# A change to a kernel

A Trainium2 kernel in raw Bass. Each change is traced through the code before it is run; then its result is given, and at the end why.

## The inputs

From the reference program:

~~~python
D_MODEL = 1024
BATCH = 1
SEQ = 512
DEPTH = 1
N_BRANCH = 4
MIX_WIDTH = D_MODEL // N_BRANCH
EPS = 1e-6
Q_BLOCK = 128
A_HEAD_DIM = 64
A_HEADS = MIX_WIDTH // A_HEAD_DIM
IDX_HEADS = 8
IDX_DIM = 32
TOPK_MAX = 256
POOL_WINDOWS = (2, 4, 8, 16)
POOL_GROUPS = len(POOL_WINDOWS)
POOL_GROUP_DIM = MIX_WIDTH // POOL_GROUPS
GMLP_CHUNK = 128
GMLP_GROUPS = 4
GMLP_GROUP_DIM = MIX_WIDTH // GMLP_GROUPS
SB_HEAD_DIM = 64
SB_HEADS = MIX_WIDTH // SB_HEAD_DIM
D_FF = ((8 * D_MODEL + 3 * 256 - 1) // (3 * 256)) * 256
SPLIT_SIZES = (
    MIX_WIDTH, MIX_WIDTH, MIX_WIDTH,
    IDX_HEADS * IDX_DIM,
    IDX_DIM,
    IDX_HEADS,
    MIX_WIDTH,
    MIX_WIDTH, MIX_WIDTH,
    MIX_WIDTH, MIX_WIDTH, MIX_WIDTH,
    N_BRANCH * D_MODEL,
)
D_IN = sum(SPLIT_SIZES)
kernel_name = "hybrid_gated_dsa_pool_gmlp_stickbreak"
_drawn_inputs = setup_inputs
def setup_inputs(seed: int = 0) -> dict:
    key = jax.random.key(seed)
    ks = jax.random.split(key, 17)
    f32 = jnp.float32
    def nrm(k, shape, s):
        return jax.random.normal(k, shape, f32) * s
    return {
        "x": nrm(ks[0], (BATCH, SEQ, D_MODEL), 1.0),
        "mix_norm": 1.0 + nrm(ks[1], (DEPTH, D_MODEL), 0.05),
        "w_in": nrm(ks[2], (DEPTH, D_MODEL, D_IN), D_MODEL ** -0.5),
        "attn_q_norm": 1.0 + nrm(ks[3], (DEPTH, A_HEAD_DIM), 0.05),
        "attn_k_norm": 1.0 + nrm(ks[4], (DEPTH, A_HEAD_DIM), 0.05),
        "pool_w": nrm(ks[5], (DEPTH, POOL_GROUPS, POOL_GROUP_DIM, POOL_GROUP_DIM), POOL_GROUP_DIM ** -0.5),
        "pool_scale": 1.0 + nrm(ks[6], (DEPTH, MIX_WIDTH), 0.05),
        "gmlp_norm": 1.0 + nrm(ks[7], (DEPTH, MIX_WIDTH), 0.05),
        "gmlp_w_s": nrm(ks[8], (DEPTH, GMLP_GROUPS, GMLP_CHUNK, GMLP_CHUNK), GMLP_CHUNK ** -0.5),
        "gmlp_b": 1.0 + nrm(ks[9], (DEPTH, GMLP_GROUPS, GMLP_CHUNK), 0.1),
        "w_branch": nrm(ks[10], (DEPTH, N_BRANCH, MIX_WIDTH, D_MODEL), MIX_WIDTH ** -0.5),
        "w_out": nrm(ks[11], (DEPTH, D_MODEL, D_MODEL), D_MODEL ** -0.5),
        "ffn_norm": 1.0 + nrm(ks[12], (DEPTH, D_MODEL), 0.05),
        "w_ffn_gate": nrm(ks[13], (DEPTH, D_MODEL, D_FF), D_MODEL ** -0.5),
        "w_ffn_up": nrm(ks[14], (DEPTH, D_MODEL, D_FF), D_MODEL ** -0.5),
        "w_ffn_down": nrm(ks[15], (DEPTH, D_FF, D_MODEL), D_FF ** -0.5),
    }
def setup_inputs(seed=0):
    import zlib
    import numpy as np
    out = dict(_drawn_inputs(seed))
    spreads = {}
    factors = {'attn_q_norm': 8.0,
     'attn_k_norm': 8.0,
     'gmlp_norm': 5.109,
     'pool_scale': 3.996,
     'gmlp_b': 2.821,
     'ffn_norm': 3.755}
    for name, (base, spread) in spreads.items():
        noise = np.random.default_rng([zlib.crc32(name.encode()), seed]).standard_normal(out[name].shape)
        drawn = base * np.exp(spread * noise) if base else spread * noise
        out[name] = __import__('jax').numpy.asarray(drawn.astype(out[name].dtype))
    for name, factor in factors.items():
        out[name] = (out[name] * factor).astype(out[name].dtype)
    return out
~~~

## The kernel

This version passes the check below. Parts that the changes do not touch are left out, as marked.

~~~python
from contextlib import ExitStack
import concourse.bass as bass
from concourse import mybir
ALU = mybir.AluOpType
ACT = mybir.ActivationFunctionType
AX = mybir.AxisListType
F32 = mybir.dt.float32
F32R = mybir.dt.float32r
BF16 = mybir.dt.bfloat16
P = 128
EPS = 1e-6
TOPK = 128
POOL_WINDOWS = (2, 4, 8, 16)
PAD = POOL_WINDOWS[-1]
HEADS = 4
HEAD_DIM = 64
IDX_HEADS = 8
IDX_DIM = 32
OUTSIDE = -3.0e38
TAKEN = -3.4e38
BETWEEN = -3.2e38
MASKED = -1.0e30
def hybrid_layer(nc, x, mix_norm, w_in, attn_q_norm, attn_k_norm, pool_w, pool_scale, gmlp_norm,
                 gmlp_w_s, gmlp_b, w_branch, w_out, ffn_norm, w_ffn_gate, w_ffn_up, w_ffn_down, out):
    _, SEQ, D = x.shape
    N_BRANCH, MIX = w_branch.shape[1:3]
    D_FF = w_ffn_gate.shape[2]
    TT = SEQ // P
    KT = D // P
    FT = D_FF // P
    MT = MIX // P
    CW = 256
    CT = CW // P
    CHUNK = KT * CW
    HALF = D // 2
    KC = CHUNK // HALF
    SCALE = float(HEAD_DIM) ** -0.5
    assert SEQ == 512 and D == 1024 and MIX == 256 and TT * P == SEQ
    widths = [MIX, MIX, MIX, IDX_HEADS * IDX_DIM, IDX_DIM, IDX_HEADS, MIX, MIX, MIX, MIX, MIX, MIX]
    names = ["aq", "ak", "av", "iq", "ik", "iw", "pin", "gu", "gv", "sq", "sk", "sv"]
    col = {n: sum(widths[:i]) for i, n in enumerate(names)}
    col["gl"] = sum(widths)
    def in_cols(w, c0, n=CW):
        return w[0, :, c0:c0 + n].rearrange("(k p) c -> p k c", p=P)
    chunks = []
    chunks.append(("rows", in_cols(w_in, col["ik"], P), KT, P, "ik"))
    chunks.append(("rows", in_cols(w_in, col["iq"]), KT, CW, "iq"))
    for n in ("aq", "ak", "av", "gv"):
        chunks.append(("toks", in_cols(w_in, col[n]), KT, CW, n))
    for n in ("gu", "pin", "sq", "sk"):
        chunks.append(("rows", in_cols(w_in, col[n]), KT, CW, n))
    chunks.append(("toks", in_cols(w_in, col["sv"]), KT, CW, "sv"))
    BRANCHES = (2, 1, 3, 0)
    O_SET = (0, 1, 2, 0)
# ... lines 55 to 58 left out
    def acc_chunks(w, k0, nk, group):
        for half in range(2):
            for k in range(0, nk, KC):
                kn = min(KC, nk - k)
                src = w[0, (k0 + k) * P:(k0 + k + kn) * P, half * HALF:(half + 1) * HALF]
                chunks.append(("acc", src.rearrange("(k p) d -> p k d", p=P), kn, HALF,
                               (group + half, k, k == 0, k + kn == nk)))
    acc_chunks(w_out, 0, KT, 0)
    MIXER_CHUNKS = len(chunks)
    PROJ_AT = [c for c in range(MIXER_CHUNKS) if chunks[c][0] == "proj"]
    PAIRS = [(D_FF // CW + 1) // 2, D_FF // CW // 2]
    FF_PART = CT * PAIRS[0]
# ... lines 71 to 78 left out
    NC = len(chunks)
    fill_at, f = [], 0
    for kind, _, _, cols, _ in chunks:
# ... lines 82 to 84 left out
    with ExitStack() as ctx:
        top = [(nc.sbuf_base + 63) // 64 * 64]
        def place(name, shape, dt=F32, at=None):
            size = 4
            for n in shape[1:]:
                size *= n
            if at is None:
                at = top[0]
                top[0] += (size + 63) // 64 * 64
            return nc.alloc_sbuf_tensor_at(name, shape, dt, offset=at)
        def sem(name):
            return ctx.enter_context(nc.semaphore(name))
        KB = 1024
        NORMS = 2 * TT * HEADS + TT
# ... lines 99 to 120 left out
        PW = PAD + SEQ
# ... lines 122 to 157 left out
        tri_r = place("tri_r", [P, P], F32R)
        one_r = place("one_r", [P, P], F32R)
        causal = place("causal", [P, SEQ])
        vrow = place("vrow", [2 * KT + 6, P])
        vcol = place("vcol", [P, 2 * KT + 6])
        ws = place("ws", [P, 4, P], at=S0 + 12 * KB)
        wsT = place("wsT", [P, 4, P])
        gb = place("gb", [P, MT, P])
        pw = place("pw", [P, MT, HEAD_DIM])
        iw = place("iw", [P, TT, IDX_HEADS])
        ramp = place("ramp", [P, MT, PAD])
        window = place("window", [P, MT])
        inv_window = place("inv_window", [P, MT])
        stat = place("stat", [P, NORMS])
        root = place("root", [P, NORMS])
        rstd = place("rstd", [P, NORMS])
        newton = place("newton", [P, NORMS])
        sums = place("sums", [P, 2 * TT])
        bn = place("bn", [P, TT, 6])
        mv = place("mv", [P, TT, 2])
        best = place("best", [P, 8])
        top_logit = place("top_logit", [P, HEADS])
        neg_top = place("neg_top", [P, HEADS])
        total = place("total", [P, HEADS])
        inv_total = place("inv_total", [P, HEADS])
        assert top[0] <= nc.sbuf_usable_end, (top[0], nc.sbuf_usable_end)
        MIXN, FFNN, PSC, GMN, QN, KN = 0, KT, 2 * KT, 2 * KT + 2, 2 * KT + 4, 2 * KT + 5
        bank = [ctx.enter_context(nc.psum_tensor(f"bank{i}", [P, 512], F32)) for i in range(8)]
        def acc_bank(a):
            return bank[2 + a % 6]
        names = """raw0 raw1 hi_ready lo_ready acc_chunks filled taken0 taken1
            x0 x1s x2 x3 vec_in ws_in gb_in pw_in gain_in x_back const_made corr_made tril_made
            squares_summed var_ready root_ready dve_step pool_step act_step
            rstd_ready h_scaled h_last_scaled h_turned h_hi_ready h_lo_ready vec_turned ws_ready ws_turned
            iw_turned iw_ready ik_hi_ready iq_hi_ready iq_stacked idx_filled relu_ready signs_ready q_hi_ready k_hi_ready stacks_ready relu_used
            qk_scaled qk_turned qk_evac
            v_normed mix_filled mixed_ready windows_summed pooled_ready pool_filled
            o_hi_ready o_lo_ready sb_filled softplus_ready stick_ready stick_hi_ready stick_lo_ready tail_filled beta_ready sb_out
            bias_ready logits_filled biased_ready neg_top_ready prob_summed prob_ready prob_turned
            probT_ready attn_out proj_added mg_hi_ready mg_lo_ready
            acc_filled x1_taken h2_scaled h2_turned h2_hi_ready h2_lo_ready
            a_hi_ready a_lo_ready stored""".split()
        S = {n: sem(n) for n in names}
        taken = [S["taken0"], S["taken1"]]
        raw_ready = [S["raw0"], S["raw1"]]
        x_ready = [S["x0"], S["x1s"], S["x2"], S["x3"]]
        hi_ready, lo_ready, filled = S["hi_ready"], S["lo_ready"], S["filled"]
        block = ctx.enter_context(nc.Block())
        O_DONE = (2, 4, 8, 10)
        D_SLOT, A_SLOT = 10, 16
        IDX_SLOT = 2
        def split_early(c):
            return IDX_SLOT <= c - 2 < IDX_SLOT + 3
        def wait_taken(eng, f):
            eng.wait_ge(taken[f % 2], f // 2 + 1)
        def wait_chunk_taken(eng, c):
            for f in range(max(fill_at[c + 1] - 2, fill_at[c]), fill_at[c + 1]):
                wait_taken(eng, f)
        def wait_used(eng, c):
            kind, _, _, _, what = chunks[c]
            if kind != "acc":
                eng.wait_ge(filled, fill_at[c + 1])
            elif what[3]:
                eng.wait_ge(S["acc_filled"], TT * (what[0] + 1))
            else:
                eng.wait_ge(S["acc_chunks"], sum(k[0] == "acc" and not k[4][3] for k in chunks[:c + 1]))
        @block.sync
        def _(sp):
            for t in range(TT):
                sp.dma_start(x_sb[:, t, :], x[0, t * P:(t + 1) * P, :]).then_inc(x_ready[t], 16)
            def load(c):
                _, src, nk, cols, _ = chunks[c]
                if c >= 2:
                    sp.wait_ge(lo_ready, c - 1)
                dst = raw[:, c % 2, 0:nk * cols].rearrange("p (k c) -> p k c", c=cols)
                sp.dma_start(dst, src).then_inc(raw_ready[c % 2], 16)
            load(0)
            sp.dma_start(vrow[0:KT, :], mix_norm[0].rearrange("(k p) -> k p", p=P)).then_inc(S["vec_in"], 16)
            sp.dma_start(vrow[KT:2 * KT, :], ffn_norm[0].rearrange("(k p) -> k p", p=P)).then_inc(S["vec_in"], 16)
            sp.dma_start(vrow[PSC:PSC + 2, :], pool_scale[0].rearrange("(k p) -> k p", p=P)).then_inc(S["vec_in"], 16)
            sp.dma_start(vrow[GMN:GMN + 2, :], gmlp_norm[0].rearrange("(k p) -> k p", p=P)).then_inc(S["vec_in"], 16)
            for r, g in ((QN, attn_q_norm), (KN, attn_k_norm)):
                for j in range(2):
                    sp.dma_start(vrow[r:r + 1, j * HEAD_DIM:(j + 1) * HEAD_DIM], g).then_inc(S["vec_in"], 16)
            for c in range(1, MIXER_CHUNKS):
                load(c)
                if c == 4:
                    wait_chunk_taken(sp, 1)
                    for block_, part in enumerate((iq_hi, iq_lo, iq_hi)):
                        for q in range(4):
                            sp.dma_start(iq_stack[32 * block_:32 * block_ + 32, q::4, :].bitcast(F32),
                                         part[32 * q:32 * q + 32, :, :].bitcast(F32))\
                                .then_inc(S["iq_stacked"], 16)
                if c == 26:
                    sp.wait_ge(S["o_lo_ready"], O_DONE[2])
                    sp.wait_ge(S["logits_filled"], HEADS * TT)
                    sp.dma_start(x_sb[:, :, :], x[0].rearrange("(t p) d -> p t d", p=P)).then_inc(S["x_back"], 16)
            sp.wait_ge(S["mg_lo_ready"], KT)
            sp.dma_start(ffn_gain[:, :], ffn_norm[0:1, :].broadcast_to([P, D])).then_inc(S["gain_in"], 16)
            for part, pairs in enumerate(PAIRS):
                at = part_at[part]
                with sp.Fori(0, pairs) as i:
                    for s, w in enumerate((w_ffn_gate, w_ffn_up)):
                        sp.wait_ge(lo_ready, 2 * i + (at + s - 1))
                        src = w[0][:, bass.ds((i + part * PAIRS[0]) * CW, CW)].rearrange("(k p) c -> p k c", p=P)
# ... lines 263 to 275 left out
            def link(ins):
                steps[0] += 1
                ins.then_inc(S["pool_step"], 1)
                pool.wait_ge(S["pool_step"], steps[0])
# ... lines 280 to 329 left out
        def _(act):
            nact = nc.scalar
            steps = [0]
            def link(ins):
                steps[0] += 1
                ins.then_inc(S["act_step"], 1)
                act.wait_ge(S["act_step"], steps[0])
            def split(c):
                n = chunks[c][2] * chunks[c][3]
                act.wait_ge(raw_ready[c % 2], 16 * (c // 2 + 1))
                if c >= 2:
                    wait_used(act, c - 2)
                nact.activation(w_hi[:, c % 2, 0:n], raw[:, c % 2, 0:n], ACT.Copy).then_inc(hi_ready, 1)
            roots = [0]
            def take_root(at):
                roots[0] += 1
                act.wait_ge(S["var_ready"], roots[0])
                nact.activation(root[:, at], stat[:, at], ACT.Sqrt).then_inc(S["root_ready"], 1)
# ... lines 348 to 362 left out
            def stack_high(queries, src, heads, scale):
                for x in range(2):
                    own = slice(64 * x, 64 * x + 64)
                    for rows in (slice(0, 64), slice(64, 128)) if queries else (own,):
                        ins = nact.activation((q_stack if queries else k_stack)[rows, heads(x), :], src[own], ACT.Copy,
                                              scale=scale)
                ins.then_inc(S["q_hi_ready" if queries else "k_hi_ready"], 1)
            def evac(c):
                kind, _, _, _, what = chunks[c]
                for f in range(fill_at[c], fill_at[c + 1]):
# ... lines 373 to 395 left out
                    elif what == "pin":
                        ins = nact.activation(pin[:, j, PAD:PW], wide, ACT.Copy)
                    elif what in ("sq", "sk"):
                        stack_high(what == "sq", b, lambda x: 2 * j + x, SCALE if what == "sq" else 1.0)
                        continue
                    elif what == "sv":
# ... lines 402 to 410 left out
            def indexer(b):
                for h in range(IDX_HEADS):
                    n = IDX_HEADS * (b - 1) + h
                    act.wait_ge(S["idx_filled"], n + 1)
                    if n >= 4:
                        act.wait_ge(S["relu_used"], n - 3)
                    w = P * (b + 1)
                    nact.activation(relu[:, n % 4, 0:w], bank[2 + n % 4][:, 0:w], ACT.Relu).then_inc(S["relu_ready"], 1)
            def turned_qk(which):
                for pair in range(2):
                    i = 2 * which + pair
                    act.wait_ge(S["qk_turned"], i + 1)
                    v = (QN, KN)[which]
                    nact.activation((qT, kT)[which][:, pair, :], bank[2 + 2 * which + pair][:, :], ACT.Copy,
                                    scale=vcol[:, v:v + 1]).then_inc(S["qk_evac"], 1)
            def softplus(h):
                if h == 0:
                    act.wait_ge(S["relu_used"], 3 * IDX_HEADS)
                act.wait_ge(S["sb_filled"], h + 1)
                if h >= 1:
                    act.wait_ge(S["tail_filled"], h)
                for i, (a, z) in enumerate(((0, 512), (512, 1024), (1024, 1280))):
                    last = nact.activation(stick_buf[:, a:z], bank[2 + 3 * (h % 2) + i][:, 0:z - a], ACT.Abs)
                link(last)
                link(nact.activation(stick_buf[:, :], stick_buf[:, :], ACT.Exp, scale=-1.0))
                nact.activation(stick_buf[:, :], stick_buf[:, :], ACT.Ln, bias=1.0).then_inc(S["softplus_ready"], 1)
            def stick_high(h):
                for i, (a, z) in enumerate(((0, 512), (512, 1024), (1024, 1280))):
                    act.wait_ge(S["stick_ready"], 3 * h + i + 1)
                    nact.activation(stick_hi[:, a:z], stick_buf[:, a:z], ACT.Copy).then_inc(S["stick_hi_ready"], 1)
            def breaking(h):
                act.wait_ge(S["tail_filled"], h + 1)
                if h >= 1:
                    act.wait_ge(S["sb_out"], h)
                for i, (a, z) in enumerate(((0, 512), (512, 1024), (1024, 1280))):
                    nact.activation(beta[:, a:z], bank[2 + 3 * (h % 2) + i][:, 0:z - a], ACT.Exp)\
                        .then_inc(S["beta_ready"], 1)
            def stick_out(h):
                act.wait_ge(S["sb_out"], h + 1)
                r = slice(64 * (h % 2), 64 * (h % 2) + 64)
                nact.activation(o_hi[r, O_SET[2], h // 2, :], bank[2 + 3 * (h % 2)][r, :], ACT.Copy)\
                    .then_inc(S["o_hi_ready"], 1)
            def soft_max(b):
                w = P * (b + 1)
                act.wait_ge(S["biased_ready"], HEADS * (b + 1))
                link(nact.mul(neg_top[:, :], top_logit[:, :], -1.0))
                for h in range(HEADS):
                    nact.activation(prob[:, h, 0:w], prob[:, h, 0:w], ACT.Exp, bias=neg_top[:, h:h + 1],
                                    accum_out=total[:, h:h + 1]).then_inc(S["prob_summed"], 1)
            def turned_prob(b):
                w = P * (b + 1)
                for h in range(HEADS):
                    act.wait_ge(S["prob_turned"], HEADS * b + h + 1)
                    if h == 0 and b >= 1:
                        act.wait_ge(S["attn_out"], b)
                    nact.activation(probT[:, h, 0:w], bank[2 + h][:, 0:w], ACT.Copy).then_inc(S["probT_ready"], 1)
            def out_parts(filled_sem, count, branch, b0, scale):
                for i in range(MT):
                    act.wait_ge(filled_sem, count)
                    s = {} if scale is None else {"scale": vcol[:, scale + i:scale + i + 1]}
                    nact.activation(o_hi[:, O_SET[branch], i, :], bank[b0 + i][:, :], ACT.Copy, **s)\
                        .then_inc(S["o_hi_ready"], 1)
            def slot(c):
                if IDX_SLOT <= c < IDX_SLOT + 3:
                    indexer(c - IDX_SLOT + 1)
                if c == 1:
                    act.wait_ge(S["ws_turned"], 1)
                    nact.activation(wsT[:, :, :], bank[7][:, :].rearrange("p (g t) -> p g t", g=4), ACT.Copy)\
                        .then_inc(S["ws_ready"], 1)
                    act.wait_ge(S["iw_turned"], 1)
                    nact.activation(iw[:, :, :], bank[6][:, 0:TT * IDX_HEADS].rearrange("p (t h) -> p t h", t=TT),
                                    ACT.Copy).then_inc(S["iw_ready"], 1)
                if c == 5:
                    take_root(slice(0, NORMS))
                if c == 6:
                    turned_qk(0)
                    turned_qk(1)
                if c == 7:
                    act.wait_ge(S["mixed_ready"], 1)
                    for i in range(MT):
                        nact.activation(o_hi[:, O_SET[0], i, :], mixed[:, i, :], ACT.Copy).then_inc(S["o_hi_ready"], 1)
                if c == 9:
                    out_parts(S["pool_filled"], 1, 1, 6, PSC)
                if D_SLOT <= c < D_SLOT + HEADS + 2:
                    k = c - D_SLOT
                    if k == 0:
                        nact.preload_act_table_set("natural_log_exp_and_others")
                    if k >= 2 and chunks[c][0] == "proj":
                        stick_out(k - 2)
                    if 1 <= k <= HEADS:
                        breaking(k - 1)
                    if k < HEADS:
                        softplus(k)
                        stick_high(k)
                if A_SLOT <= c <= A_SLOT + 2 * TT:
                    b, odd = (c - A_SLOT) // 2, (c - A_SLOT) % 2
                    if odd:
                        turned_prob(b)
                    elif b < TT:
                        soft_max(b)
                    else:
                        wait_used(act, PROJ_AT[0])
                        out_parts(S["attn_out"], TT, 3, 6, None)
            for c in range(MIXER_CHUNKS):
                if c + 1 < MIXER_CHUNKS and not split_early(c + 1):
                    split(c + 1)
                if chunks[c][0] in ("rows", "toks"):
                    evac(c)
                if split_early(c + 2):
                    split(c + 2)
                if c == D_SLOT + HEADS + 1:
                    act.wait_ge(S["sb_filled"], HEADS)
                    for queries, src in ((True, qT), (False, kT)):
                        stack_high(queries, src, lambda x: slice(x, HEADS, 2), 1.0)
                if chunks[c][0] == "proj" and chunks[c][4] == N_BRANCH - 1:
                    for d in range(KT):
                        act.wait_ge(S["proj_added"], (N_BRANCH - 2) * KT + d + 1)
                        nact.activation(h_hi[:, d, :], merged[:, d, :], ACT.Copy).then_inc(S["mg_hi_ready"], 1)
                slot(c)
            def h2_high(t):
                for half in range(2):
                    act.wait_ge(S["h2_turned"], 2 * t + half + 1)
                    ks = slice(half * KT // 2, (half + 1) * KT // 2)
                    nact.activation(h_hi[:, ks, t * P:(t + 1) * P],
                                    bank[4 + 2 * (t % 2) + half][:, :].rearrange("p (k t) -> p k t", t=P), ACT.Copy)\
                        .then_inc(S["h2_hi_ready"], 1)
            def square(a):
                t, half = a % TT, a // TT
                act.wait_ge(S["x1_taken"], a + 1)
                if a >= 2:
                    act.wait_ge(S["squares_summed"], a + 1)
                nact.activation(two[:, a % 2, :], x_sb[:, t, half * HALF:(half + 1) * HALF], ACT.Square,
                                accum_out=sums[:, a:a + 1]).then_inc(S["squares_summed"], 1)
# ... lines 544 to 581 left out
        def _(dve):
            vec = nc.vector
            steps = [0]
            def link(ins):
                steps[0] += 1
                ins.then_inc(S["dve_step"], 1)
                dve.wait_ge(S["dve_step"], steps[0])
            def split(c):
                n = chunks[c][2] * chunks[c][3]
                dve.wait_ge(hi_ready, c + 1)
                vec.tensor_tensor(w_lo[:, c % 2, 0:n], raw[:, c % 2, 0:n], w_hi[:, c % 2, 0:n].bitcast(F32),
                                  ALU.subtract).then_inc(lo_ready, 1)
            def split_half(c, second):
                n = chunks[c][2] * chunks[c][3] // 2
                part = slice(n * second, n * (second + 1))
                dve.wait_ge(hi_ready, c + 1)
                ins = vec.tensor_tensor(w_lo[:, c % 2, part], raw[:, c % 2, part], w_hi[:, c % 2, part].bitcast(F32),
                                        ALU.subtract)
                ins.then_inc(lo_ready if second else S["dve_step"], 1)
                steps[0] += not second
            roots = [0]
            def inverse_root(at):
                roots[0] += 1
                dve.wait_ge(S["root_ready"], roots[0])
                a, v, r, w = newton[:, at], stat[:, at], rstd[:, at], root[:, at]
                link(vec.reciprocal(r, w))
                link(vec.tensor_tensor(a, r, r, ALU.mult))
                link(vec.tensor_tensor(a, a, v, ALU.mult))
                link(vec.tensor_scalar(a, a, -0.5, 1.5, ALU.mult, ALU.add))
                vec.tensor_tensor(r, r, a, ALU.mult).then_inc(S["rstd_ready"], 1)
                dve.wait_ge(S["rstd_ready"], roots[0])
# ... lines 613 to 628 left out
            def constants():
                dve.wait_ge(S["const_made"], 5)
                vec.tensor_copy(one_r[:, :], neg_one[:, :])
                vec.tensor_copy(tri_r[:, :], neg_tri[:, :]).then_inc(S["signs_ready"], 1)
                dve.wait_ge(S["corr_made"], 1)
                link(vec.reciprocal(ramp[:, :, :], ramp[:, :, :]))
                for i in range(MT):
                    link(vec.tensor_scalar(ramp[:, i, :], ramp[:, i, :], window[:, i:i + 1], None, ALU.mult))
            def stack_low(queries, src, heads, tiles, scale):
                for x in range(2):
                    own, other = slice(64 * x, 64 * x + 64), slice(64 - 64 * x, 128 - 64 * x)
                    if queries:
                        ins = vec.scalar_tensor_tensor(out=q_lo[own, tiles, :], in0=src[own], scalar=scale,
                                                       in1=q_stack[own, heads(x), :].bitcast(F32),
                                                       op0=ALU.mult, op1=ALU.subtract)
                    else:
                        ins = vec.tensor_tensor(k_stack[other, heads(x), :], src[own],
                                                k_stack[own, heads(x), :].bitcast(F32), ALU.subtract)
                return ins
            def indexer(b):
                w = P * (b + 1)
# ... lines 650 to 658 left out
                dve.wait_ge(S["relu_used"], IDX_HEADS * b)
            def take_top(b, rounds, last=False):
                w = P * (b + 1)
                acc = score[:, score_at[b]:score_at[b] + w]
                for _ in range(rounds):
                    link(vec.max(best[:, :], acc))
                    link(vec.match_replace(acc, best[:, :], acc, TAKEN))
                if last:
                    vec.tensor_scalar(acc, acc, BETWEEN, MASKED, ALU.is_gt, ALU.mult).then_inc(S["bias_ready"], 1)
# ... lines 668 to 680 left out
            def norm_scale():
                inverse_root(slice(0, NORMS))
                link(vec.tensor_scalar(rstd[:, 0:16], rstd[:, 0:16], SCALE, None, ALU.mult))
                for which in range(2):
                    v = qk[:, which].rearrange("p t (h e) -> p (t h) e", h=HEADS)
                    r = rstd[:, 16 * which:16 * which + 16].unsqueeze(2).broadcast_to([P, 16, HEAD_DIM])
                    vec.tensor_tensor(v, v, r, ALU.mult).then_inc(S["qk_scaled"], 1)
                for t in range(TT):
                    vec.tensor_scalar(gv[:, t, :], gv[:, t, :], mv[:, t, 0:1], rstd[:, 32 + t:33 + t], ALU.subtract,
                                      ALU.mult).then_inc(S["v_normed"], 1)
            def gate_mixed():
# ... lines 692 to 701 left out
                for i in range(MT):
                    dve.wait_ge(S["o_hi_ready"], i + 1)
                    vec.tensor_tensor(o_lo[:, O_SET[0], i, :], mixed[:, i, :], o_hi[:, O_SET[0], i, :].bitcast(F32),
                                      ALU.subtract).then_inc(S["o_lo_ready"], 1)
            def pool_means():
                dve.wait_ge(S["windows_summed"], 1)
# ... lines 708 to 713 left out
                    last = vec.scalar_tensor_tensor(out=s[r, i, PAD:PW], in0=s[r, i, PAD:PW],
                                                    scalar=inv_window[r, g // 2:g // 2 + 1], in1=pin[r, g // 2, PAD:PW],
                                                    op0=ALU.mult, op1=ALU.subtract)
                last.then_inc(S["pooled_ready"], 1)
            def out_parts(branch, b0, scale):
                for i in range(MT):
                    dve.wait_ge(S["o_hi_ready"], O_DONE[branch] - MT + i + 1)
                    hi = o_hi[:, O_SET[branch], i, :].bitcast(F32)
                    lo = o_lo[:, O_SET[branch], i, :]
                    if scale is None:
                        ins = vec.tensor_tensor(lo, bank[b0 + i][:, :], hi, ALU.subtract)
                    else:
                        ins = vec.scalar_tensor_tensor(out=lo, in0=bank[b0 + i][:, :],
                                                       scalar=vcol[:, scale + i:scale + i + 1], in1=hi,
                                                       op0=ALU.mult, op1=ALU.subtract)
                    ins.then_inc(S["o_lo_ready"], 1)
            def stick(h):
                dve.wait_ge(S["softplus_ready"], h + 1)
                for i, (a, z) in enumerate(((0, 512), (512, 1024), (1024, 1280))):
                    vec.scalar_tensor_tensor(out=stick_buf[:, a:z], in0=bank[2 + 3 * (h % 2) + i][:, 0:z - a],
                                             scalar=0.0, in1=stick_buf[:, a:z], op0=ALU.max, op1=ALU.add)\
                        .then_inc(S["stick_ready"], 1)
            def stick_low(h):
                for i, (a, z) in enumerate(((0, 512), (512, 1024), (1024, 1280))):
                    dve.wait_ge(S["stick_hi_ready"], 3 * h + i + 1)
                    vec.tensor_tensor(stick_lo[:, a:z], stick_buf[:, a:z], stick_hi[:, a:z].bitcast(F32), ALU.subtract)\
                        .then_inc(S["stick_lo_ready"], 1)
            def stick_out(h):
                dve.wait_ge(S["o_hi_ready"], O_DONE[1] + h + 1)
                r = slice(64 * (h % 2), 64 * (h % 2) + 64)
                vec.tensor_tensor(o_lo[r, O_SET[2], h // 2, :], bank[2 + 3 * (h % 2)][r, :],
                                  o_hi[r, O_SET[2], h // 2, :].bitcast(F32), ALU.subtract).then_inc(S["o_lo_ready"], 1)
            def biased(b):
                w = P * (b + 1)
                bias = causal[:, SEQ - P:SEQ] if b == 0 else score[:, score_at[b]:score_at[b] + w]
                if b >= 1:
                    dve.wait_ge(S["bias_ready"], b)
                    dve.wait_ge(S["prob_turned"], HEADS * b)
                else:
                    dve.wait_ge(S["sb_out"], HEADS)
                for h in range(HEADS):
                    dve.wait_ge(S["logits_filled"], HEADS * b + h + 1)
                    vec.tensor_tensor_reduce(out=prob[:, h, 0:w], in0=bank[2 + h][:, 0:w], in1=bias, scale=1.0,
                                             scalar=TAKEN, op0=ALU.add, op1=ALU.max,
                                             accum_out=top_logit[:, h:h + 1]).then_inc(S["biased_ready"], 1)
            def normalised(b):
                w = P * (b + 1)
                dve.wait_ge(S["prob_summed"], HEADS * (b + 1))
                link(vec.reciprocal(inv_total[:, :], total[:, :]))
                for h in range(HEADS):
                    vec.tensor_scalar(prob[:, h, 0:w], prob[:, h, 0:w], inv_total[:, h:h + 1], None, ALU.mult)\
                        .then_inc(S["prob_ready"], 1)
            rounds = {6: (1, 4), 7: (1, 5), 8: (1, 4), 9: (1, 3), 10: (2, 5), 11: (2, 3), 12: (2, 2), 13: (2, 2),
                      14: (2, 2), 16: (2, 2), 17: (3, 4), 18: (3, 4), 19: (3, 4), 21: (3, 4)}
            assert all(sum(r for b, r in rounds.values() if b == i) * 8 == TOPK for i in (1, 2, 3))
            def slot(c):
                if c == 0:
                    constants()
                if IDX_SLOT <= c < IDX_SLOT + 3:
                    if c == IDX_SLOT:
                        dve.wait_ge(S["iw_ready"], 1)
                        dve.wait_ge(S["const_made"], 6)
                    indexer(c - IDX_SLOT + 1)
                if c == 4:
                    wait_chunk_taken(dve, 3)
                    norm_sums()
                if c == 5:
                    norm_scale()
                if c == 7:
                    gate_mixed()
                if c == 8:
                    pool_means()
                if c == 9:
                    out_parts(1, 6, PSC)
                if D_SLOT <= c < D_SLOT + HEADS + 2:
                    k = c - D_SLOT
                    if k >= 2:
                        stick_out(k - 2)
                    if k < HEADS:
                        stick(k)
                        stick_low(k)
                    if k == HEADS + 1:
                        dve.wait_ge(S["q_hi_ready"], MT + 1)
                        stack_low(True, qT, lambda x: slice(x, HEADS, 2), slice(0, MT), 1.0)
                        dve.wait_ge(S["k_hi_ready"], MT + 1)
                        stack_low(False, kT, lambda x: slice(x, HEADS, 2), None, 1.0).then_inc(S["stacks_ready"], 1)
                if A_SLOT <= c <= A_SLOT + 2 * TT:
                    b, odd = (c - A_SLOT) // 2, (c - A_SLOT) % 2
                    if not odd and b < TT:
                        biased(b)
                        normalised(b)
                    elif not odd:
                        out_parts(3, 6, None)
            def merged_low(d):
                dve.wait_ge(S["mg_hi_ready"], d + 1)
                vec.tensor_tensor(h_lo[:, d, :], merged[:, d, :], h_hi[:, d, :].bitcast(F32), ALU.subtract)\
                    .then_inc(S["mg_lo_ready"], 1)
            for c in range(MIXER_CHUNKS):
                kind, _, _, _, what = chunks[c]
                if c + 1 < MIXER_CHUNKS and kind != "proj" and not split_early(c + 1):
                    split(c + 1)
                if c in rounds:
                    b, n = rounds[c]
                    take_top(b, n, last=all(rounds[d][0] > b for d in rounds if d > c))
                if what == "ik":
                    dve.wait_ge(S["ik_hi_ready"], 1)
                    vec.tensor_tensor(ik_stack[64:96, :], bank[0][0:32, :], ik_stack[0:32, :].bitcast(F32),
                                      ALU.subtract).then_inc(taken[0], 1)
                if what == "iq":
                    for j in range(MT):
                        dve.wait_ge(S["iq_hi_ready"], j + 1)
                        b = (fill_at[c] + j) % 2
                        vec.tensor_tensor(iq_lo[:, j, :], bank[b][:, :], iq_hi[:, j, :].bitcast(F32),
                                          ALU.subtract).then_inc(taken[b], 1)
                if what in ("sq", "sk"):
                    for j in range(MT):
                        dve.wait_ge(S["q_hi_ready" if what == "sq" else "k_hi_ready"], j + 1)
                        b = (fill_at[c] + j) % 2
                        stack_low(what == "sq", bank[b], lambda x: 2 * j + x, j, SCALE).then_inc(taken[b], 1)
                if split_early(c + 2):
                    split(c + 2)
                if kind == "proj":
                    for d in range(KT):
                        if d in (2, 5):
                            split_half(c + 1, d == 5)
                        f = fill_at[c] + d
                        dve.wait_ge(filled, f + 1)
                        if d == 0:
                            wait_chunk_taken(dve, c - 1)
                        y = (what - 1) * KT + d
                        if what > 0 and y >= 2:
                            dve.wait_ge(S["proj_added"], y - 1)
                        dst = merged[:, d, :] if what == 0 else two[:, y % 2, :]
                        vec.tensor_tensor(dst, bank[f % 2][:, :], gates[:, d, :], ALU.mult)\
                            .then_inc(taken[f % 2], 1)
                        if what == N_BRANCH - 1 and d >= KT // 2:
                            merged_low(d - KT // 2)
                    if what == N_BRANCH - 1:
                        for d in range(KT // 2, KT):
                            merged_low(d)
                if kind == "acc" and what[0] == 0 and what[3]:
                    for t in range(TT):
                        a = what[0] * TT + t
                        dve.wait_ge(S["acc_filled"], a + 1)
                        if a == 0:
                            dve.wait_ge(S["x_back"], 16)
                        v = x_sb[:, t, (what[0] % 2) * HALF:(what[0] % 2 + 1) * HALF]
                        vec.tensor_tensor(v, v, acc_bank(a)[:, :], ALU.add).then_inc(S["x1_taken"], 1)
                slot(c)
            def h2_low(t):
                for half in range(2):
                    dve.wait_ge(S["h2_hi_ready"], 2 * t + half + 1)
                    ks = slice(half * KT // 2, (half + 1) * KT // 2)
                    vec.tensor_tensor(h_lo[:, ks, t * P:(t + 1) * P],
                                      bank[4 + 2 * (t % 2) + half][:, :].rearrange("p (k t) -> p k t", t=P),
                                      h_hi[:, ks, t * P:(t + 1) * P].bitcast(F32), ALU.subtract)\
                        .then_inc(S["h2_lo_ready"], 1)
            dve.wait_ge(S["squares_summed"], 2 + TT)
            link(vec.tensor_scalar(stat[:, 0:TT], sums[:, 0:TT], 1.0 / D, EPS, ALU.mult, ALU.add))
            dve.wait_ge(S["gain_in"], 16)
            def add_half(t):
                dve.wait_ge(S["acc_filled"], TT + t + 1)
                v = x_sb[:, t, HALF:D]
                vec.tensor_tensor(v, v, acc_bank(TT + t)[:, :], ALU.add).then_inc(S["x1_taken"], 1)
            def norm(t0, t1):
                dve.wait_ge(S["squares_summed"], 2 + TT + t1)
                vec.scalar_tensor_tensor(out=stat[:, t0:t1], in0=sums[:, TT + t0:TT + t1], scalar=1.0 / D,
                                         in1=stat[:, t0:t1], op0=ALU.mult, op1=ALU.add).then_inc(S["var_ready"], 1)
                inverse_root(slice(t0, t1))
                for t in range(t0, t1):
                    vec.scalar_tensor_tensor(out=h2[:, t, :], in0=x_sb[:, t, :], scalar=rstd[:, t:t + 1],
                                             in1=ffn_gain[:, :], op0=ALU.mult, op1=ALU.mult)\
                        .then_inc(S["h2_scaled"], 1)
# ... lines 887 to 932 left out
        def _(pe):
            mm = nc.tensor.matmul
            def three(dst, l_hi, l_lo, r_hi, r_lo, start, stop):
                mm(dst, l_hi, r_hi, start=start, stop=False)
                mm(dst, l_hi, r_lo, start=False, stop=False)
                return mm(dst, l_lo, r_hi, start=False, stop=stop)
            def take_bank(f):
                if f >= 2:
                    pe.wait_ge(taken[f % 2], f // 2)
                return bank[f % 2]
            def rows_chunk(slot_, cols, f0, wait_bank):
                for j in range(cols // P):
                    wait_bank(j)
                    b = bank[(f0 + j) % 2]
                    for k in range(KT):
                        w = slice(k * cols + j * P, k * cols + (j + 1) * P)
                        last = three(b[:, :], w_hi[:, slot_, w], w_lo[:, slot_, w], h_hi[:, k, :], h_lo[:, k, :],
                                     k == 0, k == KT - 1)
                    last.then_inc(filled, 1)
# ... lines 952 to 963 left out
            def proj_chunk(slot_, c, m):
                pe.wait_ge(S["o_lo_ready"], O_DONE[m])
                for d in range(KT):
                    b = take_bank(fill_at[c] + d)
                    for k in range(MT):
                        w = slice(k * D + d * P, k * D + (d + 1) * P)
                        last = three(b[:, :], w_hi[:, slot_, w], w_lo[:, slot_, w], o_hi[:, O_SET[m], k, :],
                                     o_lo[:, O_SET[m], k, :], k == 0, k == MT - 1)
                    last.then_inc(filled, 1)
# ... lines 973 to 995 left out
            def turn_h(k):
                if k >= 6:
                    pe.wait_ge(S["h_lo_ready"], k - 5)
                for t in range(TT):
                    if k == 0 and t < TT - 1:
                        pe.wait_ge(S["h_scaled"], t + 1)
                    elif k == 0:
                        pe.wait_ge(S["h_last_scaled"], 1)
                    last = nc.tensor.transpose(bank[2 + k % 6][:, t * P:(t + 1) * P], x_sb[:, t, k * P:(k + 1) * P],
                                               ident[:, :])
                last.then_inc(S["h_turned"], 1)
# ... lines 1007 to 1017 left out
            def indexer(b, heads):
                if b == 1 and heads[0] == 0:
                    pe.wait_ge(S["iq_stacked"], 16 * 12)
                w = P * (b + 1)
                for h in heads:
                    n = IDX_HEADS * (b - 1) + h
                    if n >= 4:
                        pe.wait_ge(S["relu_ready"], n - 3)
                    mm(bank[2 + n % 4][:, 0:w], iq_stack[0:96, h, b * P:(b + 1) * P], ik_stack[0:96, 0:w],
                       start=True, stop=True).then_inc(S["idx_filled"], 1)
            def turn_qk(which):
                pe.wait_ge(S["qk_scaled"], which + 1)
                pe.wait_ge(S["relu_ready"], 3 * IDX_HEADS)
                for pair in range(2):
                    for t in range(TT):
                        last = nc.tensor.transpose(bank[2 + 2 * which + pair][:, t * P:(t + 1) * P],
                                                   qk[:, which, t, pair * P:(pair + 1) * P], ident[:, :])
                    last.then_inc(S["qk_turned"], 1)
            def mix_chunks():
                pe.wait_ge(S["v_normed"], TT)
                for g in range(4):
                    for n in range(TT):
                        last = mm(bank[6 + g // 2][64 * (g % 2):64 * (g % 2) + 64, n * P:(n + 1) * P],
                                  gv[:, n, g * 64:(g + 1) * 64], wsT[:, g, :], start=True, stop=True)
                last.then_inc(S["mix_filled"], 1)
            def pool_map():
                pe.wait_ge(S["pooled_ready"], 1)
                pe.wait_ge(S["pw_in"], 64)
                pe.wait_ge(S["mixed_ready"], 1)
                for g, (s, i) in enumerate(((s2, 0), (s4, 0), (s8, 0), (s16, 0))):
                    r = slice(64 * (g % 2), 64 * (g % 2) + 64)
                    last = mm(bank[6 + g // 2][r, :], pw[r, g // 2, :], s[r, i, PAD:PW], start=True, stop=True)
                last.then_inc(S["pool_filled"], 1)
            SB_AT = ((0, 0), (1, 0), (2, 0), (1, 384))
            SB_COL = (0, 512, 1024, 896)
            def sb_logits(h):
                r = slice(64 * (h % 2), 64 * (h % 2) + 64)
                if h >= 2:
                    pe.wait_ge(S["o_lo_ready"], O_DONE[1] + h - 1)
                for j in (0, 1, 3, 2):
                    b, a = SB_AT[j]
# ... lines 1059 to 1077 left out
            def sb_values(h):
                pe.wait_ge(S["beta_ready"], 3 * (h + 1))
                r = slice(64 * (h % 2), 64 * (h % 2) + 64)
                for j in range(TT):
                    w = SEQ - j * P
                    last = mm(bank[2 + 3 * (h % 2)][r, j * P:SEQ], sv[:, j, h * 64:(h + 1) * 64],
                              beta[:, SB_COL[j]:SB_COL[j] + w], start=(j == 0), stop=(j == TT - 1), skip_group_check=True)
                last.then_inc(S["sb_out"], 1)
            def attn_logits(b):
                if b == 0:
                    pe.wait_ge(S["o_lo_ready"], O_DONE[2])
                else:
                    pe.wait_ge(S["probT_ready"], HEADS * b)
                w = P * (b + 1)
                for h in range(HEADS):
                    r = slice(64 * (h % 2), 64 * (h % 2) + 64)
                    mm(bank[2 + h][:, 0:w], q_stack[:, h, b * P:(b + 1) * P], k_stack[:, h, 0:w], start=True, stop=False)
                    mm(bank[2 + h][:, 0:w], q_lo[r, h // 2, b * P:(b + 1) * P], k_stack[r, h, 0:w],
                       start=False, stop=True).then_inc(S["logits_filled"], 1)
            def attn_turn(b):
                for h in range(HEADS):
                    pe.wait_ge(S["prob_ready"], HEADS * b + h + 1)
                    for j in range(b + 1):
                        last = nc.tensor.transpose(bank[2 + h][:, j * P:(j + 1) * P], prob[:, h, j * P:(j + 1) * P],
                                                   ident[:, :])
                    last.then_inc(S["prob_turned"], 1)
            def attn_values(b):
                for h in range(HEADS):
                    pe.wait_ge(S["probT_ready"], HEADS * b + h + 1)
                    r = slice(64 * (h % 2), 64 * (h % 2) + 64)
                    for j in range(b + 1):
                        last = mm(bank[6 + h // 2][r, b * P:(b + 1) * P], av[:, j, h * 64:(h + 1) * 64],
                                  probT[:, h, j * P:(j + 1) * P], start=(j == 0), stop=(j == b))
                last.then_inc(S["attn_out"], 1)
            def slot(c):
                if c == 1:
                    pe.wait_ge(S["tril_made"], 1)
                    for g in range(4):
                        last = nc.tensor.transpose(bank[7][:, g * P:(g + 1) * P], ws[:, g, :], ident[:, :])
                    last.then_inc(S["ws_turned"], 1)
                    pe.wait_ge(S["h_lo_ready"], KT)
                    wait_chunk_taken(pe, 0)
                    for t in range(TT):
                        last = nc.tensor.transpose(bank[6][:, t * IDX_HEADS:(t + 1) * IDX_HEADS],
                                                   ikw[32:32 + IDX_HEADS, t * P:(t + 1) * P],
                                                   ident[32:32 + IDX_HEADS, 32:32 + IDX_HEADS])
                    last.then_inc(S["iw_turned"], 1)
                if IDX_SLOT <= c < IDX_SLOT + 3:
                    indexer(c - IDX_SLOT + 1, range(0, 4))
                if c == 5:
                    pe.wait_ge(S["iw_ready"], 1)
                    pe.wait_ge(S["ws_ready"], 1)
                if c == 6:
                    turn_qk(0)
                    turn_qk(1)
                if c == 7:
                    mix_chunks()
                if c == 9:
                    pool_map()
                if D_SLOT <= c < D_SLOT + HEADS + 2:
                    k = c - D_SLOT
                    if k == 0:
                        wait_chunk_taken(pe, 8)
                        wait_chunk_taken(pe, 9)
                        pe.wait_ge(S["qk_evac"], 4)
                        pe.wait_ge(S["o_lo_ready"], O_DONE[1])
                        pe.wait_ge(S["relu_ready"], 3 * IDX_HEADS)
                        pe.wait_ge(S["signs_ready"], 1)
                    if k == 2:
                        wait_chunk_taken(pe, 10)
                    if k >= 2:
                        sb_values(k - 2)
                    if 1 <= k <= HEADS:
                        sb_tails(k - 1)
                    if k < HEADS:
                        sb_logits(k)
                if A_SLOT <= c <= A_SLOT + 2 * TT:
                    b, odd = (c - A_SLOT) // 2, (c - A_SLOT) % 2
                    if c == A_SLOT:
                        wait_chunk_taken(pe, 4)
                        pe.wait_ge(S["stacks_ready"], 1)
                    if odd:
                        attn_turn(b)
                    else:
                        if b > 0:
                            attn_values(b - 1)
                        if b < TT:
                            attn_logits(b)
            def between(c, step):
                if IDX_SLOT <= c - 1 < IDX_SLOT + 3 and step <= 2:
                    indexer(c - IDX_SLOT, range(2 + 2 * step, 4 + 2 * step))
            for c in range(1, MIXER_CHUNKS - 2):
                kind, _, _, cols, what = chunks[c]
                pe.wait_ge(hi_ready, c + 1)
                pe.wait_ge(lo_ready, c + 1)
                if kind == "rows":
                    rows_chunk(c % 2, cols, fill_at[c], lambda j: take_bank(fill_at[c] + j))
                elif kind == "toks":
                    toks_chunk(c % 2, fill_at[c], lambda j: take_bank(fill_at[c] + j), lambda step: between(c, step))
                elif kind == "proj":
                    proj_chunk(c % 2, c, what)
                else:
                    acc_chunk(c, h_hi, h_lo)
                slot(c)
            def turn_h2(t):
                pe.wait_ge(S["h2_scaled"], t + 1)
                if t >= 2:
                    pe.wait_ge(S["h2_lo_ready"], 2 * (t - 1))
                for half in range(2):
                    for k in range(KT // 2):
                        d = (half * KT // 2 + k) * P
                        last = nc.tensor.transpose(bank[4 + 2 * (t % 2) + half][:, k * P:(k + 1) * P], h2[:, t, d:d + P],
                                                   ident[:, :])
                    last.then_inc(S["h2_turned"], 1)
# ... lines 1192 to 1246 left out
_INS = ["x", "mix_norm", "w_in", "attn_q_norm", "attn_k_norm", "pool_w", "pool_scale", "gmlp_norm", "gmlp_w_s",
        "gmlp_b", "w_branch", "w_out", "ffn_norm", "w_ffn_gate", "w_ffn_up", "w_ffn_down"]
def kernel(**inputs):
# ... lines 1250 to 1255 left out
    for name in _INS:
        a = _np.ascontiguousarray(inputs[name])
        arrays[f"in_{name}_dram"] = a
        args.append(nc.dram_tensor(f"in_{name}_dram", a.shape, _mybir.dt.from_np(a.dtype), kind="ExternalInput").ap())
    shape = inputs["x"].shape
    args.append(nc.dram_tensor("out_0_dram", shape, _mybir.dt.float32, kind="ExternalOutput").ap())
    hybrid_layer(nc, *args)
    r = _run(nc, [arrays], core_ids=[0])
    return r.results[0]["out_0_dram"]
~~~

## The check

Each version is built for the chip and then run in the instruction-level simulator with its race detector on. The run must end, and the outputs must be finite and agree with the reference within bounds. A version can fail by a data race, a semaphore race, a deadlock, NaN or inf, wrong values, a read of memory that it has not written, or a refusal by the build. The simulator fills memory that was never written with NaN and refuses most reads of bytes that still belong to an earlier tile.

## Change 1, to the kernel above

~~~diff
--- before.py
+++ after.py
@@ -207,7 +207,7 @@
         D_SLOT, A_SLOT = 10, 16
         IDX_SLOT = 2
         def split_early(c):
-            return IDX_SLOT <= c - 2 < IDX_SLOT + 3
+            return IDX_SLOT <= c - 2 < IDX_SLOT + 4
         def wait_taken(eng, f):
             eng.wait_ge(taken[f % 2], f // 2 + 1)
         def wait_chunk_taken(eng, c):
@@ -482,10 +482,9 @@
                                     ACT.Copy).then_inc(S["iw_ready"], 1)
                 if c == 5:
                     take_root(slice(0, NORMS))
-                if c == 6:
+                if c == 7:
                     turned_qk(0)
                     turned_qk(1)
-                if c == 7:
                     act.wait_ge(S["mixed_ready"], 1)
                     for i in range(MT):
                         nact.activation(o_hi[:, O_SET[0], i, :], mixed[:, i, :], ACT.Copy).then_inc(S["o_hi_ready"], 1)
@@ -763,9 +762,9 @@
                 for h in range(HEADS):
                     vec.tensor_scalar(prob[:, h, 0:w], prob[:, h, 0:w], inv_total[:, h:h + 1], None, ALU.mult)\
                         .then_inc(S["prob_ready"], 1)
-            rounds = {6: (1, 4), 7: (1, 5), 8: (1, 4), 9: (1, 3), 10: (2, 5), 11: (2, 3), 12: (2, 2), 13: (2, 2),
-                      14: (2, 2), 16: (2, 2), 17: (3, 4), 18: (3, 4), 19: (3, 4), 21: (3, 4)}
-            assert all(sum(r for b, r in rounds.values() if b == i) * 8 == TOPK for i in (1, 2, 3))
+            rounds = {6: [(1, 5)], 7: [(1, 6)], 8: [(1, 2)], 10: [(1, 3)], 11: [(2, 4)], 12: [(2, 2)], 13: [(2, 2)],
+                      14: [(2, 2)], 16: [(2, 4)], 17: [(2, 2), (3, 2)], 18: [(3, 5)], 19: [(3, 3)], 21: [(3, 6)]}
+            assert all(sum(r for d in rounds for b, r in rounds[d] if b == i) * 8 == TOPK for i in (1, 2, 3))
             def slot(c):
                 if c == 0:
                     constants()
@@ -812,9 +811,6 @@
                 kind, _, _, _, what = chunks[c]
                 if c + 1 < MIXER_CHUNKS and kind != "proj" and not split_early(c + 1):
                     split(c + 1)
-                if c in rounds:
-                    b, n = rounds[c]
-                    take_top(b, n, last=all(rounds[d][0] > b for d in rounds if d > c))
                 if what == "ik":
                     dve.wait_ge(S["ik_hi_ready"], 1)
                     vec.tensor_tensor(ik_stack[64:96, :], bank[0][0:32, :], ik_stack[0:32, :].bitcast(F32),
@@ -825,11 +821,15 @@
                         b = (fill_at[c] + j) % 2
                         vec.tensor_tensor(iq_lo[:, j, :], bank[b][:, :], iq_hi[:, j, :].bitcast(F32),
                                           ALU.subtract).then_inc(taken[b], 1)
+                if what == "sq":
+                    dve.wait_ge(S["o_lo_ready"], O_DONE[0])
                 if what in ("sq", "sk"):
                     for j in range(MT):
                         dve.wait_ge(S["q_hi_ready" if what == "sq" else "k_hi_ready"], j + 1)
                         b = (fill_at[c] + j) % 2
                         stack_low(what == "sq", bank[b], lambda x: 2 * j + x, j, SCALE).then_inc(taken[b], 1)
+                for b, n in rounds.get(c, ()):
+                    take_top(b, n, last=(c == max(d for d in rounds for e, _ in rounds[d] if e == b)))
                 if split_early(c + 2):
                     split(c + 2)
                 if kind == "proj":
@@ -1127,11 +1127,10 @@
                 if c == 5:
                     pe.wait_ge(S["iw_ready"], 1)
                     pe.wait_ge(S["ws_ready"], 1)
-                if c == 6:
+                if c == 7:
+                    mix_chunks()
                     turn_qk(0)
                     turn_qk(1)
-                if c == 7:
-                    mix_chunks()
                 if c == 9:
                     pool_map()
                 if D_SLOT <= c < D_SLOT + HEADS + 2:
~~~

### Trace

1. The hunks in order.
 - `split_early`: the early set of chunks grows from 4, 5, 6 to 4, 5, 6, 7. It touches `raw`, `w_hi` and `w_lo` slot 1, `hi_ready` and `lo_ready`.
 - ScalarE slot: `turned_qk` moves from 6 to 7, ahead of the `mixed_ready` wait. It touches `qT`, `kT`, banks 2-5 and `qk_evac`.
 - `rounds`: lists replace tuples. Index 9 goes and 17 has two entries.
 - VectorE loop: `take_top` moves below the stack work, and a wait on `o_lo_ready` is added at "sq". It touches `score`, `best`, `q_lo` and `k_stack`.
 - TensorE slot: 6 is emptied, and 7 now runs `mix_chunks` and then `turn_qk`. It touches banks 6-7 and 2-5, `gv` and `qk`.

2. Chunk numbers: 0 ik, 1 iq, 2 aq, 3 ak, 4 av, 5 gv, 6 gu, 7 pin, 8 sq, 9 sk, 10 sv. Is every chunk still split exactly once and in order on ScalarE?
 - c=2 gives split(3), then split(4) after evac.
 - c=3 gives 5, c=4 gives 6 and c=5 gives 7.
 - At c=6, chunk 7 is early and is skipped, and `split_early(8)` is 6 < 6, false.
 - c=7 gives 8, and the usual path follows.

 VectorE uses the same tests around its own loop, so `hi_ready` = c+1 and `lo_ready` = c+1 still name the right chunk.

3. Can the earlier split(7) overwrite slot 1 too soon?
 - ScalarE waits `raw_ready[1]` for 16·4 = 64. `load(7)` waits `lo_ready` 6, so VectorE has finished split(5), which read `raw` and `w_hi` slot 1.
 - ScalarE also runs `wait_used(act, 5)`, which is `filled >= fill_at[6]`, so TensorE's reads of chunk 5 are complete.
 - VectorE writes `w_lo` slot 1 after `hi_ready` 8, which inherits that order.

4. Can it hang?
 - TensorE chunk 5 needs `hi_ready` and `lo_ready` 6, both raised at c=3. Its index work needs `relu_ready` from ScalarE slot 4, which is reached before split(7).
 - `evac(5)` precedes split(7), so the result banks are released first.
 - ScalarE then enters slot 5 and waits `var_ready` 2, which comes from VectorE slot 4. VectorE reaches slot 4 without needing split(7).
 - VectorE's wait for `hi_ready` 8 comes only at c=5, and ScalarE meets nothing from VectorE slot 5 before raising it.

 The bodies of `norm_sums` and `toks_chunk` are partly left out; their position relative to `evac(5)` is unchanged. No cycle appears in the printed part.

5. Slot 7 across the engines.
 - TensorE finishes chunk 7. `mix_chunks` waits `v_normed` 4, raised in VectorE slot 5, and `turn_qk` waits `qk_scaled` 1 and 2 and `relu_ready` 24.
 - ScalarE waits `qk_turned` 1..4, then `mixed_ready`, then raises `o_hi_ready`.
 - VectorE's `gate_mixed` (partly left out) ends by waiting `o_hi_ready` 1 and 2.

 Does TensorE need anything from VectorE slot 7 inside this group? `turn_qk` waits only on slot 5 products and old relu counts, so ScalarE gets past `turned_qk` and VectorE is served. No hang.

6. Banks.
 - `turn_qk` writes banks 2-5 after `relu_ready` 24, so ScalarE's reads of the index logits are finished. ScalarE reads each bank after its `qk_turned` count.
 - The next writer of banks 2-5 is slot 10, behind `qk_evac` 4. Banks 6-7 belong to the mix; `pool_map` waits `mixed_ready`.
 - VectorE may read 6-7 while TensorE writes 2-5. Those are different banks, and the Trainium skill's page "PSUM" measures different banks as free of collision.

7. What did the old order give implicitly? `turn_qk` used to precede chunk 7's `filled` and `mix_filled`. Now the writes of `pin`, of the window sums and of `mixed` may happen while TensorE still reads `qk`. That is a race only if one of them shares bytes with `qk`. The placements of `qk`, `pin`, `s2` to `s16` and `mixed` are in left-out lines, as are the Pool waits. Nothing printed shows an overlap, so this stays open. `q_lo` and the stack writes at chunks 8 and 9 follow `filled` of a later TensorE chunk, hence follow `turn_qk`.

8. Does moving `take_top` remove an order on VectorE? The Trainium skill's page "VectorE: DVE Perf Modes" says the drain does not make a same-engine read-after-write safe, so `link` counts matter.
 - At c=8 the four links used to stand between `gate_mixed` and `stack_low`. Now `dve.wait_ge(S["o_lo_ready"], O_DONE[0])` stands there with value 2. `gate_mixed` raises exactly two, and the only later raisers are later VectorE instructions, so one set of increments meets the wait.
 - At c=9 no links remain between `pool_means` and the `k_stack` writes. `pool_means` touches `pin` and the `s` buffers. `k_stack` cannot lie over the `s` buffers, since `pool_map` reads them at TensorE slot 9, after the chunk whose filling lets `k_stack` be written. Over `pin`, ScalarE's `stack_high` for sk would already have raced before the change: chunk 9 needs nothing from VectorE later than split(9) and the `stack_low` for sq, both issued before `pool_means`. So the lost links protected nothing visible there.
 - In slot 9, `out_parts` reads `o_hi` and banks after `o_hi_ready`.

9. Round sums.
 - b=1: 5+6+2+3 = 16.
 - b=2: 4+2+2+2+4+2 = 16.
 - b=3: 2+5+3+6 = 16.

 Each times 8 is 128 = `TOPK`. `last` is true at 10 for b=1, at 17 for b=2 and at 21 for b=3, so `bias_ready` runs 1, 2, 3. `biased(1)` runs in slot 18, `biased(2)` in 20 and `biased(3)` in 22, all later in VectorE order.

10. c=17, both entries. The four instructions of b=2 are linked, then an unlinked `tensor_scalar` rewrites b=2's score. The next `vec.max` reads b=3's range and writes `best`, whose earlier reader was linked. Could `score_at` ranges overlap? All three are separate data that live together already: b=2 and b=3 scores both exist from slot 4. Closed.

11. b=1 now ends at c=10, beside ScalarE's first `softplus`. Could `stick_buf` cover b=1's score? That score is read as bias in slot 18, after all the stick work, so the passing program could not have shared it. Loop variables `b` and `n` are reassigned before each later use.

12. Weighing: counts, banks, split order and waits all close. The riskiest access is `turn_qk` reading `qk` after chunk 7 and the mix. Its writers are closed by `pe.wait_ge(S["qk_scaled"], which + 1)` and its PSUM side by `relu_ready` 24, while reuse of `qk`'s bytes by `pin`, `mixed` or window sums stays unseen. The added `o_lo_ready` wait replaces the one order visibly lost. The forecast is a pass, with a data race on `qk`'s bytes as the main alternative.

Verdict before the run: it passes the check (chance of passing: 70 in 100).

### Result

The version passed the check.

## Why change 1 passed

A near version failed with a data race:

~~~text
RaceCondition: Single-core race (core 0)
WRITE(q_lo_83) without proper synchronization with prior op READ(mixed_52) which is DVE instruction #114, but this WRITE is only synchronized with DVE instructions through #113.
Prior Instruction I-1422 : DVE TensorTensor wait:S[o_hi_ready]>=1 out=[dt.float32r@o_lo_62_set:[[3072, 128], [1, 512]]] in=[dt.float32@mixed_52_set:[[1024, 128], [1, 512]], dt.float32@o_hi_61_set:[[3072, 128], [1, 512]]] op=AluOpType.subtract  update:S[o_lo_ready]++1
[cut]
~~~

From that version to this one:

~~~diff
--- before.py
+++ after.py
@@ -822,4 +822,6 @@
                         vec.tensor_tensor(iq_lo[:, j, :], bank[b][:, :], iq_hi[:, j, :].bitcast(F32),
                                           ALU.subtract).then_inc(taken[b], 1)
+                if what == "sq":
+                    dve.wait_ge(S["o_lo_ready"], O_DONE[0])
                 if what in ("sq", "sk"):
                     for j in range(MT):
~~~

The weak place is VectorE's passage from slot 7 to the "sq" stack work of c=8. `gate_mixed` ends with two subtractions that read `mixed` and raise `o_lo_ready`. `stack_low` then writes `q_lo`.

In the passing kernel `take_top` for c=8, entry `(1, 4)`, stood between them. Its four rounds make eight `link` waits, so VectorE had seen its earlier instructions complete. Change 1 moves `take_top` below the stack writes.

`dve.wait_ge(S["o_lo_ready"], O_DONE[0])`, value 2, restores the order, because both `mixed` readers must have completed. The near version differs only by lacking that wait. Its message names `WRITE(q_lo_83)` against `READ(mixed_52)`, DVE instruction #114, synchronized only through #113. I-1422 is the subtraction that waits `o_hi_ready`>=1 and updates `o_lo_ready`.

That a race is reported for this pair implies that `q_lo` and `mixed` share bytes; their placements are left out. The deciding rule comes from the message: program order on VectorE does not count as completion. The Trainium skill states this for a same-engine read-after-write, not for this write-after-read. The near version on a chip: not run.

The trace in hindsight. Step 8 decided it: it found the order lost between `gate_mixed` and `stack_low` and closed it with the value-2 wait. One false count there: "the four links used to stand". Four rounds with two `link` calls each give eight. Step 12's "riskiest access is `turn_qk` reading `qk`" missed that the demonstrated risk is `q_lo` over `mixed`, which the trace never named. The pass settles, for the simulator, step 7's open doubt about reuse of `qk`'s bytes and the lost links at c=9 in step 8. Steps 4, 5, 7 and 8 leaned on left-out parts: `norm_sums`, `toks_chunk`, `gate_mixed`, `pool_means` and the placements.

To carry over. When a block whose links make VectorE wait for its own work is moved, check which later reads and writes relied on those waits, even between differently named buffers, and that a wait that covers the earlier access, or an explicit drain, replaces them.
